# A change to a kernel

A Trainium2 kernel in Tile for eight cores. Each change is traced through the code before it is run; then its result is given, and at the end why.

## The inputs

From the reference program:

~~~python
D_MODEL = 1024
BATCH = 1
SEQ = 256
DEPTH = 2
CTX_LEN = 256
GRID_W = 64
N_HEADS = 8
HEAD_DIM = 64
ATT_W = N_HEADS * HEAD_DIM
WIN_ROWS = 8
WIN_COLS = 16
HY_W = 512
HY_ORDER = 2
HY_SHORT = 3
HY_EMB = 33
HY_BANDS = (HY_EMB - 1) // 2
HY_FILT = 64
HY_DECAY_TARGET = 1e-2
HY_FAST_PCT = 0.3
HY_SLOW_PCT = 1.5
HY_MAX_DECAY = math.log(HY_DECAY_TARGET) / HY_FAST_PCT
HY_MIN_DECAY = math.log(HY_DECAY_TARGET) / HY_SLOW_PCT
HY_DECAY_SHIFT = 0.05
PROJ_W = 3 * ATT_W + 3 * HY_W + 2 * D_MODEL
D_FF = 2816
N_EXPERTS = 8
TOP_K = 2
N_DENSE = (DEPTH + 1) // 2
N_MOE = DEPTH // 2
N_MOD = 6
EPS = 1e-6
kernel_name = "hybrid_na_hyena_moe_dit_block"
~~~

The reference program's inputs, by name, type and shape, before any split over the cores:

~~~text
x: bfloat16 [1, 256, 1024]
c: bfloat16 [1, 1024]
ctx: bfloat16 [1, 256, 1024]
c_ctx: bfloat16 [1024]
w_mod: bfloat16 [2, 1024, 6144]
b_mod: bfloat16 [2, 6144]
norm1_g: bfloat16 [2, 1024]
norm2_g: bfloat16 [2, 1024]
w_in: bfloat16 [2, 1024, 5120]
rpb: bfloat16 [2, 8, 15, 31]
hy_conv_w: bfloat16 [2, 3, 1536]
hy_conv_b: bfloat16 [2, 1536]
hy_w1: bfloat16 [2, 33, 64]
hy_b1: bfloat16 [2, 64]
hy_w2: bfloat16 [2, 64, 64]
hy_b2: bfloat16 [2, 64]
hy_w3: bfloat16 [2, 64, 1024]
hy_freq: bfloat16 [2, 2, 64]
hy_bias: bfloat16 [2, 2, 512]
w_pa: bfloat16 [2, 512, 1024]
w_pb: bfloat16 [2, 512, 1024]
w_o: bfloat16 [2, 1024, 1024]
ffn_w1: bfloat16 [1, 1024, 2816]
ffn_w3: bfloat16 [1, 1024, 2816]
ffn_w2: bfloat16 [1, 2816, 1024]
moe_router: bfloat16 [1, 1024, 8]
moe_w1: bfloat16 [1, 8, 1024, 2816]
moe_w3: bfloat16 [1, 8, 1024, 2816]
moe_w2: bfloat16 [1, 8, 2816, 1024]
final_g: bfloat16 [1024]
~~~

## The kernel

This version passes the check below. Parts that the changes do not touch are left out, as marked.

~~~python
import math
import numpy as np
import ml_dtypes
from concourse import mybir
import concourse.bass as bass
BF = mybir.dt.bfloat16
F32 = mybir.dt.float32
F16 = mybir.dt.float16
F32R = mybir.dt.float32r
ACT = mybir.ActivationFunctionType
ALU = mybir.AluOpType
AX = mybir.AxisListType
G8 = [list(range(8))]
EPS = 1e-6
C8 = ("core_a", "core_b", "hbm")
NEG = -1e30
FSET = {"fw1", "fw3", "fw2", "ysl", "ysc", "ogc", "mgc", "PTc", "cvb0c", "cvb1c", "cvb2c", "cvfc", "ztc",
        "ht1c", "ht2c", "hYc", "htfc", "hzc", "oc", "m1c", "m2c", "mc", "ft1l", "fs1l", "ft3l", "ft1c", "fs1c", "ft3c",
        "ffgl", "ffgc", "prc0", "prc1"}
def input_shard_spec():
    return {
        "c": (None, C8),
# ... lines 23 to 36 left out
def _bf(a):
    return np.ascontiguousarray(np.asarray(a, np.float32).astype(ml_dtypes.bfloat16))
def _h(a):
    return np.ascontiguousarray(np.asarray(a, np.float32).astype(np.float16))
def _f(a):
    return np.ascontiguousarray(np.asarray(a, np.float32))
# ... lines 43 to 51 left out
    pos = np.arange(256, dtype=np.float32)
# ... lines 53 to 58 left out
    win = np.exp(-dist[:, None] * rates[None, :]) + 0.05
    win = win.reshape(2, 128, 2, 8, 64).transpose(3, 1, 0, 2, 4).reshape(8, 128, 256)
# ... lines 61 to 65 left out
    ident = np.eye(128)
# ... lines 67 to 70 left out
def kernel(tc, ins, outs):
    from contextlib import ExitStack
    with ExitStack() as es:
        _body(tc, ins, outs, es)
def _body(tc, ins, outs, es):
    nc = tc.nc
    V, S, P, T = nc.vector, nc.scalar, nc.gpsimd, nc.tensor
    dma = nc.sync.dma_start
# ... lines 79 to 83 left out
    dpool = es.enter_context(tc.tile_pool(name="dr", bufs=1, space=bass.MemoryType.DRAM))
    pools = {}
    def mt(shape, dt=BF, name="t", tag=None, pool=None):
        tag = tag or name
        pool = pool or pools.get("F" if tag in FSET else None, pm)
        return pool.tile(shape, dt, name=name, tag=tag)
    def pt(name="mm", shape=(128, 512), dt=F32, bufs=5):
        return ps.tile(list(shape), dt, name=name, tag=name, bufs=bufs)
    def ptr(shape, dt=BF):
        return ps.tile(list(shape), dt, name="tr", tag="tr", bufs=3)
    epool_cm = tc.sbuf_pool(name="early", bufs=1)
    ep = epool_cm.__enter__()
    def et(shape, dt=BF, name="t"):
        return ep.tile(shape, dt, name=name, tag=name)
    adma = nc.scalar.dma_start
    PI = math.pi
    craw = et([128, 2], BF, "craw")
    dma(out=craw[:, 0:1], in_=ins["c"].rearrange("o p -> p o"))
    dma(out=craw[:, 1:2], in_=ins["c_ctx"].rearrange("(p o) -> p o", o=1))
    wmf = ins["w_mod"]
    def load_wm(i):
        t = ep.tile([128, 2048], BF, name=f"wm{i}", tag="wm", bufs=2)
        dma(out=t[:], in_=wmf[i // 3, :, (i % 3) * 2048:(i % 3 + 1) * 2048])
        return t
# ... lines 108 to 110 left out
    ident = blk[:, 0:128]
# ... lines 112 to 122 left out
        dma(out=xt[:, 2 * s:2 * s + 2, :], in_=ins[nm][0].rearrange("(t p) d -> p t d", p=128))
    dma(out=blh[:, 0:128], in_=dr["blh"][:, 0:128])
# ... lines 125 to 139 left out
    win = [et([128, 8, 640], BF, "win0"), mt([128, 8, 640], BF, "win1")]
    PIECES = [(0, 1536, 64), (64, 0, 64), (128, 2048, 64), (192, 512, 64), (256, 2560, 64), (320, 1024, 64),
              (384, 3072, 128), (512, 4096, 128)]
    def load_win(l):
        wv = ins["w_in"][l].rearrange("(k p) f -> p k f", p=128)
        for d0, s0, w in PIECES:
            dma(out=win[l][:, :, d0:d0 + w], in_=wv[:, :, bass.ds(pid * w + s0, w)])
    load_win(0)
    dma(out=blh[:, 128:896], in_=dr["blh"][:, 128:896])
    hw3b = et([128, 2, 64], BF, "hw3b")
    for l in range(2):
        dma(out=hw3b[l * 64:l * 64 + 64], in_=ins["hy_w3"][l].rearrange("k (o c) -> k o c", o=2)[:, :, bass.ds(pid * 64, 64)])
    cW = et([128, 2, 128], BF, "cW")
    dma(out=cW[:], in_=dr["cW"][bass.ds(pid, 1), :, :].rearrange("o p (t f) -> p (o t) f", t=2))
    hrow = et([28, 64], BF, "hrow")
    dma(out=hrow[0:18, :], in_=ins["hy_conv_w"].rearrange("l j (s c) -> (l j s) c", s=3)[:, bass.ds(pid * 64, 64)])
    dma(out=hrow[18:24, :], in_=ins["hy_conv_b"].rearrange("l (s c) -> (l s) c", s=3)[:, bass.ds(pid * 64, 64)])
    dma(out=hrow[24:28, :], in_=ins["hy_bias"].rearrange("l o c -> (l o) c")[:, bass.ds(pid * 64, 64)])
    rpd = dpool.tile([30, 64, 128], BF, name="rpd")
    dma(out=rpd[:, :, :], in_=rp[:].unsqueeze(1).to_broadcast([30, 64, 128]))
    cI = mt([96, 4, 256], F16, "cI")
    dma(out=cI[:], in_=dr["cI"][:, :].rearrange("p (q f) -> p q f", q=4))
    oh = mt([128, 8], F32, "oh")
    dma(out=oh[:], in_=dr["oh"][bass.ds(pid, 1), :, :].rearrange("o p e -> p (o e)"))
    xo = et([128, 4, 128], BF, "xo")
    for s, nm in enumerate(("x", "ctx")):
        dma(out=xo[:, 2 * s:2 * s + 2, :],
            in_=ins[nm][0].rearrange("(t p) d -> p t d", p=128)[:, :, bass.ds(pid * 128, 128)])
    bm = mt([128, 2, 2, 256], BF, "bm")
    def load_bm(l):
        for r in range(4):
            base = rpd[:, :, :]
            src = bass.AP(base.tensor, base.offset + (l * 15 + 7 - r) * 8192 + 63, [[127, 64], [8192, 4], [1, 64]])
            p0 = (r % 2) * 64
            dma(out=bm[p0:p0 + 64, l, r // 2, :].rearrange("p (i k) -> p i k", i=4), in_=src)
    load_bm(0)
    wpab = [None, None]
    wo = [None, None]
    def load_merge(l):
        wpab[l] = mt([128, 8, 128], BF, "wpab")
        wo[l] = mt([128, 8, 128], BF, "wo")
        dma(out=wpab[l][0:64], in_=ins["w_pb"][l].rearrange("(r c) f -> c r f", c=64))
        dma(out=wpab[l][64:128], in_=ins["w_pa"][l].rearrange("(r c) f -> c r f", c=64))
        dma(out=wo[l][:], in_=ins["w_o"][l].rearrange("(k p) f -> p k f", p=128))
    FT = [(0, 128), (128, 128), (256, 96)]
    def allgather(dst, src, pat="R p f -> S p R f", stream=None):
        with tc.collective(replica_groups=G8, shared_outs=[dst], sems=1, stream=stream) as cc:
            (recv,) = cc.sems
            inc = cc.remote_dma_broadcast_einops(dst, src, remote_sem=recv, repeat=pat)
            cc.wait_inc(recv, inc, acquire=[dst])
    def alltoall(dst, src, pat="R p S f -> S p R f", stream=None):
        with tc.collective(replica_groups=G8, shared_outs=[dst], sems=1, stream=stream) as cc:
            (recv,) = cc.sems
            inc = cc.remote_dma_broadcast_einops(dst, src, remote_sem=recv, rearrange=pat)
            cc.wait_inc(recv, inc, acquire=[dst])
    def tt(e, out, a, b, op):
        return e.tensor_tensor(out=out, in0=a, in1=b, op=op)
    def ts(e, out, a, s1, op0, s2=None, op1=None):
        if op1 is None:
            return e.tensor_scalar(out=out, in0=a, scalar1=s1, scalar2=None, op0=op0)
        return e.tensor_scalar(out=out, in0=a, scalar1=s1, scalar2=s2, op0=op0, op1=op1)
    def stt(out, a, sc, b, op0, op1):
        return V.scalar_tensor_tensor(out=out, in0=a, scalar=sc, in1=b, op0=op0, op1=op1)
    mhalf = mt([128, 1], F32, "mhalf")
    V.memset(mhalf[:], -0.5)
    def rpow(out, a):
        return P.tensor_tensor(out=out, in0=a, in1=mhalf[:].to_broadcast(list(a.shape)), op=ALU.pow)
    M, A, SUB = ALU.mult, ALU.add, ALU.subtract
    def act(out, in_, f, **kw):
        return S.activation(out, in_, f, **kw)
    onesq = mt([128, 128], BF, "onesq")
    V.memset(onesq[:], 1.0)
    ones16 = mt([128, 16], BF, "ones16")
    V.memset(ones16[:], 1.0 / 16384.0)
    identf = mt([128, 128], F32, "identf")
    onesr = mt([128, 128], F32R, "onesr")
    V.tensor_copy(onesr[:], onesq[:])
    PEE = mybir.EngineType.PE
    cs = mt([128, 2], F16, "cs")
    act(cs[:], craw[:], ACT.Silu)
    mp = pt()
    for j in range(16):
        T.matmul(mp[:, 2 * j:2 * j + 2], lhsT=wm0[:, j * 128:(j + 1) * 128], rhs=cs[:], start=True, stop=True)
    ms0 = et([128, 32], F32, "ms0")
    V.tensor_copy(ms0[:], mp[:, 0:32])
    mg0 = et([128, 8, 32], F32, "mg0")
    allgather(mg0[:], ms0[:])
    V.tensor_copy(identf[:], ident)
    trp = ptr([128, 128])
    T.transpose(trp[:], rows[:], ident)
    bT = mt([128, 128], F32, "bT")
    V.tensor_copy(bT[:], trp[:])
    h1 = et([128, 8, 512], F16, "h1")
    ss = mt([128, 4], F32, "ss")
    xn = et([128, 4, 1024], F16, "xn")
    scr = win[1][:].rearrange("p k f -> p (k f)")
    junk, junkv = scr[:, 0:1024], scr[:, 1024:2048]
    rs = mt([128, 4], F32, "rs")
    for s in (1, 0):
        q0, q1 = 2 * s, 2 * s + 1
        act(junk, xt[:, q0, :], ACT.Square, accum_out=ss[:, q0:q0 + 1])
        V.scalar_tensor_tensor(out=junkv, in0=xt[:, q1, :], scalar=1.0, in1=xt[:, q1, :], op0=M, op1=M,
                               accum_out=ss[:, q1:q1 + 1])
        c2 = slice(2 * s, 2 * s + 2)
        ts(V, rs[:, c2], ss[:, c2], 1.0 / 1024, M, EPS, A)
        rpow(rs[:, c2], rs[:, c2])
        for q in (q0, q1):
            ts(V, xn[:, q, :], xt[:, q, :], rs[:, q:q + 1], M)
    hfp = ptr([128, 4])
    T.transpose(hfp[:], hfrow[:], ident[0:4, 0:4])
    hf = mt([128, 4], F32, "hf")
    V.tensor_copy(hf[:], hfp[:])
    fb = mt([128, 2], F32, "fb")
    tt(V, fb[:], hf[:, 0:2], hf[:, 2:4], M)
    hw1 = et([33, 128], F32, "hw1")
    V.tensor_copy(hw1[:], hw1b[:].rearrange("k l f -> k (l f)"))
    hw2 = et([128, 128], F32, "hw2")
    V.tensor_copy(hw2[:], hw2b[:])
    def sine(dst, psrc, o):
        arg = et([128, 256], F32, "sarg")
        ts(V, arg[:], psrc, hf[:, 2 + o:3 + o], M, fb[:, o:o + 1], A)
        kk = et([128, 256], F32, "skk")
        ts(V, kk[:], arg[:], 1.0 / (2 * PI), M, 12582912.0, A)
        ts(V, kk[:], kk[:], 12582912.0, SUB, -2 * PI, M)
        tt(V, arg[:], arg[:], kk[:], A)
        ts(V, arg[:], arg[:], 3.1415925, ALU.min, -3.1415925, ALU.max)
        act(dst, arg[:], ACT.Sin)
# ... lines 267 to 276 left out
    V.tensor_reduce(out=red0[:], in_=mg0[:].rearrange("p r c -> p c r"), axis=AX.X, op=A)
# ... lines 278 to 301 left out
    HA = mt([96, 2, 2, 4, 64], F16, "HA")
    HB = mt([96, 2, 2, 4, 64], F16, "HB")
    def filters():
# ... lines 305 to 313 left out
        for l in range(2):
            p4 = pt()
            for q in range(4):
                for t2 in range(2):
                    T.matmul(p4[0:96, q * 128:(q + 1) * 128], lhsT=cF[:, t2, q * 96:(q + 1) * 96], rhs=hw[:, l, t2, :],
                             start=(t2 == 0), stop=(t2 == 1))
            pv = p4[0:96, :].rearrange("p (q o c) -> p o q c", q=4, o=2)
            for d in range(2):
                act(HA[:, l, :, 2 * d:2 * d + 2, :], pv[:, :, 0:2, :], ACT.Copy, scale=1.0 / 16)
            act(HB[:, l, :, 2:4, :], pv[:, :, 2:4, :], ACT.Copy, scale=1.0 / 16)
            act(HB[:, l, :, 0:2, :], pv[:, :, 2:4, :], ACT.Copy, scale=-1.0 / 16)
    def mask_bias(l):
        for qt in range(2):
            tt(V, bm[:, l, qt, :].rearrange("p (i k) -> p i k", i=4),
               bm[:, l, qt, :].rearrange("p (i k) -> p i k", i=4),
               cmask.unsqueeze(1).to_broadcast([128, 4, 64]), ALU.min)
    xres = [mt([128, 256], F32, "xr0"), mt([128, 256], F32, "xr1")]
    def own_x():
        for s in range(2):
            tp = ptr([128, 256])
            for q in range(2):
                T.transpose(tp[:, q * 128:(q + 1) * 128], xo[:, 2 * s + q, :], ident)
            act(xres[s][:], tp[:], ACT.Copy)
    ms1 = et([128, 160], F32, "ms1")
    mg1 = et([128, 8, 160], F32, "mg1")
    red1 = et([128, 160], F32, "red1")
    def mods_rest():
        mp2 = pt()
        n = 0
        for i in range(1, 6):
            w = load_wm(i)
            for j in range(16):
                T.matmul(mp2[:, 2 * n:2 * n + 2], lhsT=w[:, j * 128:(j + 1) * 128], rhs=cs[:], start=True, stop=True)
                n += 1
        V.tensor_copy(ms1[:], mp2[:, 0:160])
        allgather(mg1[:], ms1[:])
        V.tensor_reduce(out=red1[:], in_=mg1[:].rearrange("p r c -> p c r"), axis=AX.X, op=A)
        tt(V, Mod[:].rearrange("p l j s -> p (l j) s")[:, 16:96, :], red1[:].rearrange("p (j s) -> p j s", s=2),
           bT[:, 16:96].unsqueeze(2).to_broadcast([128, 80, 2]), A)
    def scale_q(l):
        ts(P, win[l][:, :, 64:128], win[l][:, :, 64:128], 0.125, M)
    def cw(l, j, s):
        i = (l * 3 + j) * 3 + s
        return hc[:, i:i + 1]
    def cb(l, s):
        return hc[:, 18 + 3 * l + s:19 + 3 * l + s]
    def hbias(l, o):
        return hc[:, 24 + 2 * l + o:25 + 2 * l + o]
    NAMES = ("l", "c")
    def proj(l, s, rhs, rstd, bias, full=True):
        n = NAMES[s]
        u = []
        for m in range(3):
            pp = pt()
            ut = mt([128, 256], F16, f"u{m}{n}")
            if full:
                for k in range(8):
                    T.matmul(pp[:, 0:256], lhsT=win[l][:, k, m * 128:(m + 1) * 128], rhs=rhs(k),
                             start=(k == 0), stop=(k == 7))
                sl = slice(0, 128)
            else:
                if m == 0:
                    u.append(None)
                    continue
                for k in range(8):
                    T.matmul(pp[64:128, 0:256], lhsT=win[l][:, k, m * 128 + 64:(m + 1) * 128], rhs=rhs(k),
                             start=(k == 0), stop=(k == 7))
                sl = slice(64, 128)
            if rstd is None:
                act(ut[sl, :], pp[sl, 0:256], ACT.Copy)
            else:
                tmp = mt([128, 256], F16, f"utmp{n}")
                tt(V, tmp[sl, :], pp[sl, 0:256], rstd[sl, :], M)
                ts(V, ut[sl, :], tmp[sl, :], bias[sl, m, s:s + 1], A)
            u.append(ut)
        g = []
        if full:
            for m in (3, 4):
                pp = pt()
                for k in range(8):
                    T.matmul(pp[:, 0:256], lhsT=win[l][:, k, m * 128:(m + 1) * 128], rhs=rhs(k),
                             start=(k == 0), stop=(k == 7))
                gt = mt([128, 256], F16, f"g{m}{n}")
                if rstd is None:
                    act(gt[:], pp[:, 0:256], ACT.Tanh, scale=0.5)
                else:
                    tmp = mt([128, 256], F32, f"gtmp{n}")
                    tt(V, tmp[:], pp[:, 0:256], rstd[:], M)
                    act(gt[:], tmp[:], ACT.Tanh, scale=0.5, bias=bias[:, m, s:s + 1])
                ts(V, gt[:], gt[:], 1.0, A, (1.0 / 32, 2.0)[m - 3], M)
                g.append(gt)
        return u, g
    def vtok(u2, s):
        n = NAMES[s]
        tp = ptr([128, 2, 64], F16)
        for q in range(2):
            T.transpose(tp[:, q, :], u2[64:128, q * 128:(q + 1) * 128], identh[64:128, 64:128])
        vt = mt([128, 2, 64], F16, f"vt{n}")
        act(vt[:], tp[:], ACT.Copy)
        return vt
    def attention(l, s, u, kv, o):
        n = NAMES[s]
        nk = len(kv)
        PT = mt([128, 2 * nk, 256], F16, f"PT{n}")
# ... lines 418 to 444 left out
    def hyena(l, s, u, o):
# ... lines 446 to 457 left out
        for od in range(2):
# ... lines 459 to 471 left out
            Y = mt([96, 4, 64], F16, f"hY{n}")
            tt(V, t1[:], up[0:96, 0:256], HA[:, l, od].rearrange("p q c -> p (q c)"), M)
            tt(V, t2_[:], up[0:96, 128:384], HB[:, l, od].rearrange("p q c -> p (q c)"), M)
            tt(V, Y[:].rearrange("p q c -> p (q c)"), t1[:], t2_[:], A)
            yp = pt()
            for q in range(4):
# ... lines 478 to 480 left out
            if od == 0:
                z2 = mt([64, 256], F16, f"hz{n}")
                tt(V, z2[:], tf[:], cv[1][:], M)
                zin = z2
            else:
                tt(V, o[0:64, :], tf[:], cv[2][:], M)
    def merge(l, s, o, g, gate):
        n = NAMES[s]
        og = mt([128, 8, 256], F16, f"og{n}")
        allgather(og[:], o[:], stream=n)
        pb, pa = pt(), pt()
        for r in range(8):
            T.matmul(pb[:, 0:256], lhsT=wpab[l][0:64, r, :], rhs=og[0:64, r, :], start=(r == 0), stop=(r == 7))
            T.matmul(pa[:, 0:256], lhsT=wpab[l][64:128, r, :], rhs=og[64:128, r, :], start=(r == 0), stop=(r == 7))
        m1 = mt([128, 256], F32, f"m1{n}")
        m2 = mt([128, 256], F32, f"m2{n}")
        m = mt([128, 256], F16, f"m{n}")
        tt(V, m1[:], g[0][:], pa[:, 0:256], M)
        tt(V, m2[:], g[1][:], pb[:, 0:256], M)
        tt(V, m[:], m1[:], m2[:], A)
        mg = mt([128, 8, 256], F16, f"mg{n}")
        allgather(mg[:], m[:], stream=n)
        pw = pt()
        for k in range(8):
            T.matmul(pw[:, 0:256], lhsT=wo[l][:, k, :], rhs=mg[:, k, :], start=(k == 0), stop=(k == 7))
        stt(xres[s][:], pw[:, 0:256], gate, xres[s][:], M, A)
    def send_x(s, scale):
        n = NAMES[s]
        xa = mt([128, 256], BF, f"xa{n}")
        ts(V, xa[:], xres[s][:], scale, M)
        sq = mt([128, 256], BF, f"sq{n}")
        act(sq[:], xres[s][:], ACT.Square)
        xg = mt([128, 8, 256], BF, f"xg{n}")
        allgather(xg[:], xa[:], stream=n)
        sp = pt()
        T.matmul(sp[0:16, 0:256], lhsT=ones16[:], rhs=sq[:], start=True, stop=True)
        sr = mt([16, 256], BF, f"sr{n}")
        V.tensor_copy(sr[:], sp[0:16, 0:256])
        sg = mt([128, 256], BF, f"sg{n}")
        allgather(sg[:], sr[:], pat="R p f -> S (R p) f", stream=n)
        rp_ = pt()
        for q in range(2):
            T.matmul(rp_[:, q:q + 1], lhsT=sg[:, q * 128:(q + 1) * 128], rhs=onesq[:, 0:1], start=True, stop=True)
        r2 = mt([128, 2], F32, f"r2{n}")
        ts(V, r2[:], rp_[:, 0:2], EPS, A)
        rpow(r2[:], r2[:])
        dgr = mt([128, 2, 128], F32R, f"dgr{n}", tag="dgr")
        for q in range(2):
            ts(V, dgr[:, q, :], identf[:], r2[:, q:q + 1], M)
        rb = pt()
        T.matmul(rb[:, 0:256], lhsT=onesr[:], rhs=dgr[:].rearrange("p q t -> p (q t)"), start=True, stop=True)
        rstd = mt([128, 256], F32, f"rstd{n}")
        act(rstd[:], rb[:, 0:256], ACT.Copy)
        return xg, rstd
    def ffn0(s, xg, rstd, bias):
        n = NAMES[s]
        gt = mt([128, 3, 256], BF, f"ffg{n}")
        for i, (o, w) in enumerate(FT):
            p1, p3 = pt(), pt()
            for k in range(8):
                T.matmul(p1[0:w, 0:256], lhsT=fw1[:, k, o:o + w], rhs=xg[:, k, :], start=(k == 0), stop=(k == 7))
            for k in range(8):
                T.matmul(p3[0:w, 0:256], lhsT=fw3[:, k, o:o + w], rhs=xg[:, k, :], start=(k == 0), stop=(k == 7))
            t1 = mt([128, 256], F32, f"ft1{n}")
            s1 = mt([128, 256], F32, f"fs1{n}")
            t3 = mt([128, 256], F32, f"ft3{n}")
            tt(V, t1[0:w, :], p1[0:w, 0:256], rstd[0:w, :], M)
            act(s1[0:w, :], t1[0:w, :], ACT.Silu, bias=bias[0:w, i, s:s + 1])
            tt(V, t3[0:w, :], p3[0:w, 0:256], rstd[0:w, :], M)
            stt(gt[0:w, i, :], t3[0:w, :], bias[0:w, 3 + i, s:s + 1], s1[0:w, :], A, M)
        ys = mt([128, 8, 256], BF, f"ys{n}")
        for d2 in range(4):
            pp = pt()
            for h in range(2):
                dk = 2 * d2 + h
                for i, (o, w) in enumerate(FT):
                    T.matmul(pp[:, h * 256:(h + 1) * 256], lhsT=fw2[0:w, i, dk * 128:(dk + 1) * 128],
                             rhs=gt[0:w, i, :], start=(i == 0), stop=(i == 2))
            dst = ys[:, 2 * d2:2 * d2 + 2, :].rearrange("p a b -> p (a b)")
            if d2 % 2 == 0:
                act(dst, pp[:], ACT.Copy)
            else:
                V.tensor_copy(dst, pp[:])
        yr = mt([128, 8, 256], BF, f"og{n}")
        alltoall(yr[:], ys[:], stream=n)
        pp = pt()
        for r in range(8):
            T.matmul(pp[:, 0:256], lhsT=ident, rhs=yr[:, r, :], start=(r == 0), stop=(r == 7))
        stt(xres[s][:], pp[:, 0:256], own(0, 5, s), xres[s][:], M, A)
    ownM = mt([128, 2, 6, 2], F32, "ownM")
    ownG = mt([128, 32 // 8, 1], F32, "ownG")
    def own(l, m, s):
        return ownM[:, l, m, s:s + 1]
    def bias_cols(w, cols, shift, name):
        bp = pt()
        for i, (wt, o, wd) in enumerate(cols):
            for k in range(8):
                T.matmul(bp[0:wd, 2 * i:2 * i + 2], lhsT=wt[:, k, o:o + wd], rhs=shift[:, k, :],
                         start=(k == 0), stop=(k == 7))
        b = mt([128, len(cols), 2], F32, name)
        nn = len(cols)
        V.memset(b[:], 0.0)
        for i, (wt, o, wd) in enumerate(cols):
            V.tensor_copy(b[0:wd, i, :], bp[0:wd, 2 * i:2 * i + 2])
        return b
    scale_q(0)
    hs = lambda s: (lambda k: h1[:, k, s * 256:(s + 1) * 256])
    uc, gc = proj(0, 1, hs(1), None, None)
    ul, gl = proj(0, 0, hs(0), None, None)
# ... lines 590 to 598 left out
    dma(out=rt[:], in_=ins["moe_router"][0])
    tmpo = et([128, 24, 8], F32, "tmpo")
    tt(V, tmpo[:].rearrange("p (a s) e -> p a s e", s=2),
       Mod[:].rearrange("p l (m k) s -> p (l m) s k", k=8),
       oh[:].unsqueeze(1).unsqueeze(1).to_broadcast([128, 12, 2, 8]), M)
    V.tensor_reduce(out=ownM[:].rearrange("p l m s -> p (l m s)"), in_=tmpo[:], axis=AX.X, op=A)
    tt(V, tmpo[:, 0:4, :], bT[:, 96:128].rearrange("p (a e) -> p a e", e=8),
       oh[:].unsqueeze(1).to_broadcast([128, 4, 8]), M)
    V.tensor_reduce(out=ownG[:].rearrange("p a o -> p (a o)"), in_=tmpo[:, 0:4, :], axis=AX.X, op=A)
    oA = mt([128, 3, 2], F32, "oA")
    for i, (l, m, gi) in enumerate(((0, 4, 2), (1, 1, 1), (1, 4, 3))):
        ts(V, oA[:, i, :], ownM[:, l, m, :], 1.0, A, ownG[:, gi, :], M)
    hg = mt([128, 2, 2], F32, "hg")
    for l in range(2):
        ts(V, hg[:, l, :], ownM[:, l, 2, :], 16.0, M)
    sh20 = mt([128, 8, 2], F16, "sh20")
    V.tensor_copy(sh20[:], Mod[:, 0, 24:32, :])
# ... lines 616 to 619 left out
    pools["F"] = fpool_cm.__enter__()
    fw1 = mt([128, 8, 352], BF, "fw1")
    fw3 = mt([128, 8, 352], BF, "fw3")
    fw2 = mt([128, 3, 1024], BF, "fw2")
    dma(out=fw1[:], in_=ins["ffn_w1"][0].rearrange("(k p) f -> p k f", p=128))
    dma(out=fw3[:], in_=ins["ffn_w3"][0].rearrange("(k p) f -> p k f", p=128))
    for i, (o, n) in enumerate(FT):
        dma(out=fw2[0:n, i, :], in_=ins["ffn_w2"][0, o:o + n, :])
    mw1 = mt([128, 8, 2816], BF, "mw1")
    mw3a = mt([128, 4, 2816], BF, "mw3a")
    w1v = ins["moe_w1"][0, 0].rearrange("(k p) f -> p k f", p=128)
    w3v = ins["moe_w3"][0, 0].rearrange("(k p) f -> p k f", p=128)
    for k in range(8):
        dma(out=mw1[:, k, :], in_=w1v[:, k, :])
    for k in range(4):
        dma(out=mw3a[:, k, :], in_=w3v[:, k, :])
    vc = vtok(uc[2], 1)
    vl = vtok(ul[2], 0)
    ol = mt([128, 256], F16, "ol")
    oc = mt([128, 256], F16, "oc")
    attention(0, 0, ul, [(ul[1], vl), (uc[1], vc)], ol)
    hyena(0, 0, ul, ol)
    attention(0, 1, uc, [(uc[1], vc)], oc)
    hyena(0, 1, uc, oc)
    bf0 = bias_cols(None, [(fw1, o, w) for o, w in FT] + [(fw3, o, w) for o, w in FT], sh20, "bf0")
    merge(0, 0, ol, gl, hg[:, 0, 0:1])
    merge(0, 1, oc, gc, hg[:, 0, 1:2])
    xs = [send_x(0, oA[:, 0, 0:1]), send_x(1, oA[:, 0, 1:2])]
    scale_q(1)
    for s in (0, 1):
        ffn0(s, xs[s][0], xs[s][1], bf0)
    load_merge(1)
    fpool_cm.__exit__(None, None, None)
    del pools["F"]
    lp = es.enter_context(tc.sbuf_pool(name="late", bufs=1, reuse_waits="tile"))
    mw3b = lp.tile([128, 4, 2816], BF, name="mw3b")
    for k in range(4):
        dma(out=mw3b[:, k, :], in_=w3v[:, 4 + k, :])
    mw2 = lp.tile([128, 22, 1024], BF, name="mw2")
    w2v = ins["moe_w2"][0, 0].rearrange("(k p) f -> p k f", p=128)
    for k in range(0, 22, 2):
        dma(out=mw2[:, k:k + 2, :], in_=w2v[:, k:k + 2, :])
    bp1 = bias_cols(None, [(win[1], m * 128, 128) for m in range(5)], sh11, "bp1")
    ts(V, bp1[:, 3:5, :], bp1[:, 3:5, :], 0.5, M)
    xs = [send_x(0, oA[:, 1, 0:1]), send_x(1, oA[:, 1, 1:2])]
    uc, _ = proj(1, 1, lambda k: xs[1][0][:, k, :], xs[1][1], bp1, full=False)
    ul, gl = proj(1, 0, lambda k: xs[0][0][:, k, :], xs[0][1], bp1)
    vc = vtok(uc[2], 1)
    vl = vtok(ul[2], 0)
    ol = mt([128, 256], F16, "ol")
    attention(1, 0, ul, [(ul[1], vl), (uc[1], vc)], ol)
    hyena(1, 0, ul, ol)
    merge(1, 0, ol, gl, hg[:, 1, 0:1])
    x3 = xres[0]
    sh2 = mt([128, 8], F32, "sh2")
    V.tensor_copy(sh2[:], Mod[:, 1, 24:32, 0])
    shb = mt([128, 128], BF, "shb")
    ts(V, shb[:], onesq[:], own(1, 3, 0), M)
    xa = mt([128, 256], BF, "xal")
    ts(V, xa[:], x3[:], oA[:, 2, 0:1], M)
    sq = mt([128, 256], BF, "sql")
    act(sq[:], x3[:], ACT.Square)
    rpp = pt()
    for q in range(2):
        T.matmul(rpp[:, q * 9:q * 9 + 8], lhsT=xa[:, q * 128:(q + 1) * 128], rhs=rt[:], start=True, stop=True)
        T.matmul(rpp[:, q * 9 + 8:q * 9 + 9], lhsT=sq[:, q * 128:(q + 1) * 128], rhs=onesq[:, 0:1], start=True, stop=True)
    T.matmul(rpp[:, 18:26], lhsT=shb[:], rhs=rt[:], start=True, stop=True)
    rl = mt([128, 26], F32, "rl")
    V.tensor_copy(rl[:], rpp[:, 0:26])
    rg = mt([128, 8, 26], F32, "rg")
    allgather(rg[:], rl[:], stream="l")
    tp = ptr([128, 2, 128])
    for q in range(2):
        T.transpose(tp[:, q, :], xa[:, q * 128:(q + 1) * 128], ident)
    xtk = mt([128, 256], BF, "xtk", tag="u0l")
    act(xtk[:], tp[:].rearrange("p a b -> p (a b)"), ACT.Copy)
    xtg = mt([128, 8, 2, 128], BF, "xgl")
    allgather(xtg[:].rearrange("p r a b -> p r (a b)"), xtk[:], stream="l")
    rr = mt([128, 26], F32, "rr")
    V.tensor_reduce(out=rr[:], in_=rg[:].rearrange("p r c -> p c r"), axis=AX.X, op=A)
    rstd = mt([128, 2], F32, "rst2")
    ssv = rr[:, 0:18].rearrange("p (t c) -> p t c", t=2)
    ts(V, rstd[:], ssv[:, :, 8], 1.0 / 1024, M, EPS, A)
    rpow(rstd[:], rstd[:])
    lg = mt([128, 2, 8], F32, "lg")
    m8 = mt([128, 2, 8], F32, "m8")
    lo = mt([128, 2], F32, "lo")
    l8 = mt([128, 2, 8], F32, "l8")
    for q in range(2):
        stt(lg[:, q, :], ssv[:, q, 0:8], rstd[:, q:q + 1], rr[:, 18:26], M, A)
        V.max(m8[:, q, :], lg[:, q, :])
    tt(V, l8[:], lg[:], oh[:].unsqueeze(1).to_broadcast([128, 2, 8]), M)
    V.tensor_reduce(out=lo[:], in_=l8[:], axis=AX.X, op=A)
    msk = mt([128, 2], F32, "msk")
    tt(V, msk[:], lo[:], m8[:, :, 1], ALU.is_ge)
    mskb = mt([128, 2], BF, "mskb")
    V.tensor_copy(mskb[:], msk[:])
    dd = mt([128, 2], F32, "dd")
    tt(V, dd[:], m8[:, :, 0], m8[:, :, 1], A)
    stt(dd[:], lo[:], 2.0, dd[:], M, SUB)
    gw = mt([128, 2], F32, "gw")
    act(gw[:], dd[:], ACT.Tanh, scale=0.5)
    ts(V, gw[:], gw[:], 0.5, M, 0.5, A)
    tt(V, gw[:], gw[:], msk[:], M)
    rm = mt([128, 2], F32, "rm")
    tt(V, rm[:], rstd[:], msk[:], M)
    cp = pt()
    T.matmul(cp[:, 0:1], lhsT=tri, rhs=mskb[:, 0:1], start=True, stop=True)
    T.matmul(cp[:, 1:2], lhsT=onesq[:], rhs=mskb[:, 0:1], start=True, stop=False)
    T.matmul(cp[:, 1:2], lhsT=tri, rhs=mskb[:, 1:2], start=False, stop=True)
    pos = mt([128, 2], F32, "pos")
    V.tensor_copy(pos[:], cp[:, 0:2])
    io = mt([128, 256], F32, "io", tag="dgr")
    P.iota(io[:], pattern=[[1, 256]], base=1, channel_multiplier=0, allow_small_or_imprecise_dtypes=True)
    Pg = mt([128, 2, 256], BF, "Pg", tag="rstdl")
    Pw = mt([128, 2, 256], BF, "Pw", tag="m1l")
    for q in range(2):
        ts(V, Pg[:, q, :], io[:], pos[:, q:q + 1], ALU.is_equal, rm[:, q:q + 1], M)
        ts(V, Pw[:, q, :], io[:], pos[:, q:q + 1], ALU.is_equal, gw[:, q:q + 1], M)
    NB = 2
    CB = 128
    hgT = mt([128, 8, CB], BF, "hgT", tag="PTl")
    sgt = mt([128, 4, CB], F32, "sgt", tag="wpab")
    gff = mt([128, 22, CB], BF, "gff", tag="win1")
    PwT = mt([128, NB, 256], BF, "PwT", tag="m2l")
    yg = mt([128, NB, 1024], BF, "yg", tag="mgl")
    for b in range(NB):
        bs = slice(b * CB, (b + 1) * CB)
        tp = ptr([128, 256])
        for q in range(2):
            T.transpose(tp[:, q * 128:(q + 1) * 128], Pw[:, q, bs], ident)
        act(PwT[:, b, :], tp[:], ACT.Copy)
        for k4 in range(2):
            pp = pt()
            for kk in range(4):
                k = 4 * k4 + kk
                for q in range(2):
                    T.matmul(pp[:, kk * CB:(kk + 1) * CB], lhsT=xtg[:, k, q, :], rhs=Pg[:, q, bs],
                             start=(q == 0), stop=(q == 1))
            tt(V, hgT[:, 4 * k4:4 * k4 + 4, :], pp[:].rearrange("p (k c) -> p k c", k=4),
               sh2[:, 4 * k4:4 * k4 + 4].unsqueeze(2).to_broadcast([128, 4, CB]), A)
        for f0 in range(0, 22, 4):
            nf = min(4, 22 - f0)
            p1, p3 = pt(), pt()
            for wi, pp in ((0, p1), (1, p3)):
                for fi in range(nf):
                    f = f0 + fi
                    for k in range(8):
                        wt = mw1[:, k] if wi == 0 else (mw3a[:, k] if k < 4 else mw3b[:, k - 4])
                        T.matmul(pp[:, fi * CB:(fi + 1) * CB], lhsT=wt[:, f * 128:(f + 1) * 128],
                                 rhs=hgT[:, k, :], start=(k == 0), stop=(k == 7))
            sv = sgt[:, 0:nf, :].rearrange("p a b -> p (a b)")
            act(sv, p1[:, 0:nf * CB], ACT.Silu)
            tt(V, gff[:, f0:f0 + nf, :].rearrange("p a b -> p (a b)"), sv, p3[:, 0:nf * CB], M)
        for h in range(2):
            pp = pt()
            for f in range(22):
                T.matmul(pp[:], lhsT=gff[:, f, :], rhs=mw2[:, f, h * 512:(h + 1) * 512], start=(f == 0), stop=(f == 21))
            act(yg[:, b, h * 512:(h + 1) * 512], pp[:], ACT.Copy)
    yt = mt([128, 8, 2, 128], BF, "ytm", tag="xgl")
    for q in range(2):
        for h in range(2):
            pp = pt()
            for b in range(NB):
                T.matmul(pp[:], lhsT=PwT[:, b, q * 128:(q + 1) * 128], rhs=yg[:, b, h * 512:(h + 1) * 512],
                         start=(b == 0), stop=(b == NB - 1))
            V.tensor_copy(yt[:, 4 * h:4 * h + 4, q, :], pp[:].rearrange("p (a b) -> p a b", a=4))
    yr = mt([128, 8, 256], BF, "ogl")
    alltoall(yr[:], yt[:].rearrange("p r a b -> p r (a b)"), stream="l")
    xp = pt()
    for q in range(2):
        T.transpose(xp[:, q * 128:(q + 1) * 128], x3[:, q * 128:(q + 1) * 128], identf[:])
    x3t = mt([128, 256], F32, "x3t", tag="gtmpl")
    act(x3t[:], xp[:, 0:256], ACT.Copy)
    dg = mt([128, 128], BF, "dg")
    dgl = mt([128, 128], F32, "dgl", tag="cvb2l")
    onesf = mt([128, 128], F32, "onesf", tag="cvb1l")
    V.memset(onesf[:], 1.0)
    ts(V, dgl[:], identf[:], own(1, 5, 0), M)
    gp = pt()
    T.matmul(gp[:, 0:128], lhsT=onesf[:], rhs=dgl[:], start=True, stop=True)
    grow = mt([128, 128], F32, "grow", tag="ht1l")
    act(grow[:], gp[:, 0:128], ACT.Copy)
    yp = pt()
    for r in range(8):
        T.matmul(yp[:, 0:256], lhsT=ident, rhs=yr[:, r, :], start=(r == 0), stop=(r == 7))
    yv = mt([128, 2, 128], F32, "yv", tag="cvfl")
    tt(V, yv[:], yp[:, 0:256].rearrange("p (a b) -> p a b", a=2), grow[:].unsqueeze(1).to_broadcast([128, 2, 128]), M)
    x4 = mt([128, 256], BF, "x4", tag="u1l")
    tt(V, x4[:], yv[:].rearrange("p a b -> p (a b)"), x3t[:], A)
    xf = mt([128, 8, 2, 128], BF, "xf", tag="mgl")
    allgather(xf[:].rearrange("p r a b -> p r (a b)"), x4[:], stream="l")
    gf = mt([128, 1024], BF, "gf", tag="HA")
    fg = ins["final_g"]
    dma(out=gf[:], in_=fg.rearrange("(o d) -> o d", o=1).to_broadcast([128, 1024]))
    fin = mt([128, 2, 1024], BF, "fin", tag="xgc")
    fss = mt([128, 2], F32, "fss")
    junk2 = mt([128, 1024], BF, "junk2", tag="bm")
    for q in range(2):
        act(junk2[:].rearrange("p (r d) -> p r d", r=8), xf[:, :, q, :], ACT.Square, accum_out=fss[:, q:q + 1])
    ts(V, fss[:], fss[:], 1.0 / 1024, M, EPS, A)
    rpow(fss[:], fss[:])
    ov = outs[0][0].rearrange("(t p) d -> p t d", p=128)
# ... lines 823 to 825 left out
        dma(out=ov[:, q, :], in_=fin[:, q, :])
~~~

## The check

Each version is built for the chip and then run in the instruction-level simulator with its race detector on. The run must end, and the outputs must be finite and agree with the reference within bounds. A version can fail by a data race, a semaphore race, a deadlock, NaN or inf, wrong values, a read of memory that it has not written, or a refusal by the build. The simulator fills memory that was never written with NaN and refuses most reads of bytes that still belong to an earlier tile. Tile gives a tile its slot at its first write; tiles of one tag take their slots in the order in which the code first writes them, while other ready work may be reordered; a deadlock over slots is found when the kernel is built. The race detector takes semaphore waits and drains, with what follows from them, as order. Queue order serves between TensorE's matmuls and transposes, except in the row-tile case below; on another engine it does not order a compute instruction's write after an earlier compute instruction's read, whatever the distance. It also counts as data races, when nothing orders them, two engines on one PSUM bank and 32-partition quadrant, reads included; two matmuls from different row tiles of one tiling mode into one bank and quadrant; and two Pool instructions in which different Q7 cores both read or both write the same 16 partitions, the cores being counted from each operand's start partition. A wait on an engine's compute instruction covers its earlier compute instructions. Most reads of SBUF or PSUM bytes last written under another tensor's name are refused, padding included.

## Change 1, to the kernel above

~~~diff
--- before.py
+++ after.py
@@ -182,11 +182,22 @@
         dma(out=wpab[l][64:128], in_=ins["w_pa"][l].rearrange("(r c) f -> c r f", c=64))
         dma(out=wo[l][:], in_=ins["w_o"][l].rearrange("(k p) f -> p k f", p=128))
     FT = [(0, 128), (128, 128), (256, 96)]
+    wq, wdone = [], []
+    info = mybir.DependencyInfo(mybir.DependencyClass.Sync, mybir.DependencyReason.DATA)
+    def wflush(n, gate):
+        for i in range(min(n, len(wq))):
+            d, src = wq.pop(0)
+            ins_ = dma(out=d, in_=src)
+            if len(wdone) > 1:
+                tc.add_manual_dep(ins_.ins, wdone[-2].ins.name, info, reason="weight queue")
+            if i < 2 and gate is not None:
+                tc.add_manual_dep(ins_.ins, gate.ins.name, info, reason="weight gate")
+            wdone.append(ins_)
     def allgather(dst, src, pat="R p f -> S p R f", stream=None):
         with tc.collective(replica_groups=G8, shared_outs=[dst], sems=1, stream=stream) as cc:
             (recv,) = cc.sems
             inc = cc.remote_dma_broadcast_einops(dst, src, remote_sem=recv, repeat=pat)
-            cc.wait_inc(recv, inc, acquire=[dst])
+            return cc.wait_inc(recv, inc, acquire=[dst])
     def alltoall(dst, src, pat="R p S f -> S p R f", stream=None):
         with tc.collective(replica_groups=G8, shared_outs=[dst], sems=1, stream=stream) as cc:
             (recv,) = cc.sems
@@ -209,8 +220,6 @@
         return S.activation(out, in_, f, **kw)
     onesq = mt([128, 128], BF, "onesq")
     V.memset(onesq[:], 1.0)
-    ones16 = mt([128, 16], BF, "ones16")
-    V.memset(ones16[:], 1.0 / 16384.0)
     identf = mt([128, 128], F32, "identf")
     onesr = mt([128, 128], F32R, "onesr")
     V.tensor_copy(onesr[:], onesq[:])
@@ -360,7 +369,7 @@
     def hbias(l, o):
         return hc[:, 24 + 2 * l + o:25 + 2 * l + o]
     NAMES = ("l", "c")
-    def proj(l, s, rhs, rstd, bias, full=True):
+    def proj(l, s, rhs, rstd, bias, full=True, gate=None):
         n = NAMES[s]
         u = []
         for m in range(3):
@@ -368,8 +377,10 @@
             ut = mt([128, 256], F16, f"u{m}{n}")
             if full:
                 for k in range(8):
-                    T.matmul(pp[:, 0:256], lhsT=win[l][:, k, m * 128:(m + 1) * 128], rhs=rhs(k),
-                             start=(k == 0), stop=(k == 7))
+                    mm = T.matmul(pp[:, 0:256], lhsT=win[l][:, k, m * 128:(m + 1) * 128], rhs=rhs(k),
+                                  start=(k == 0), stop=(k == 7))
+                if m == 0 and gate:
+                    gate(mm)
                 sl = slice(0, 128)
             else:
                 if m == 0:
@@ -506,23 +517,19 @@
         stt(xres[s][:], pw[:, 0:256], gate, xres[s][:], M, A)
     def send_x(s, scale):
         n = NAMES[s]
-        xa = mt([128, 256], BF, f"xa{n}")
-        ts(V, xa[:], xres[s][:], scale, M)
+        xa = mt([128, 258], BF, f"xa{n}")
         sq = mt([128, 256], BF, f"sq{n}")
         act(sq[:], xres[s][:], ACT.Square)
-        xg = mt([128, 8, 256], BF, f"xg{n}")
-        allgather(xg[:], xa[:], stream=n)
+        ts(V, xa[:, 0:256], xres[s][:], scale, M)
         sp = pt()
-        T.matmul(sp[0:16, 0:256], lhsT=ones16[:], rhs=sq[:], start=True, stop=True)
-        sr = mt([16, 256], BF, f"sr{n}")
-        V.tensor_copy(sr[:], sp[0:16, 0:256])
-        sg = mt([128, 256], BF, f"sg{n}")
-        allgather(sg[:], sr[:], pat="R p f -> S (R p) f", stream=n)
-        rp_ = pt()
         for q in range(2):
-            T.matmul(rp_[:, q:q + 1], lhsT=sg[:, q * 128:(q + 1) * 128], rhs=onesq[:, 0:1], start=True, stop=True)
+            T.matmul(sp[:, q:q + 1], lhsT=sq[:, q * 128:(q + 1) * 128], rhs=onesq[:, 0:1], start=True, stop=True)
+        V.tensor_copy(xa[:, 256:258], sp[:, 0:2])
+        xg = mt([128, 8, 258], BF, f"xg{n}")
+        wi = allgather(xg[:], xa[:], stream=n)
         r2 = mt([128, 2], F32, f"r2{n}")
-        ts(V, r2[:], rp_[:, 0:2], EPS, A)
+        V.tensor_reduce(out=r2[:], in_=xg[:, :, 256:258].rearrange("p r c -> p c r"), axis=AX.X, op=A)
+        ts(V, r2[:], r2[:], 1.0 / 1024, M, EPS, A)
         rpow(r2[:], r2[:])
         dgr = mt([128, 2, 128], F32R, f"dgr{n}", tag="dgr")
         for q in range(2):
@@ -531,16 +538,18 @@
         T.matmul(rb[:, 0:256], lhsT=onesr[:], rhs=dgr[:].rearrange("p q t -> p (q t)"), start=True, stop=True)
         rstd = mt([128, 256], F32, f"rstd{n}")
         act(rstd[:], rb[:, 0:256], ACT.Copy)
-        return xg, rstd
+        return xg[:, :, 0:256], rstd
     def ffn0(s, xg, rstd, bias):
         n = NAMES[s]
         gt = mt([128, 3, 256], BF, f"ffg{n}")
         for i, (o, w) in enumerate(FT):
             p1, p3 = pt(), pt()
             for k in range(8):
-                T.matmul(p1[0:w, 0:256], lhsT=fw1[:, k, o:o + w], rhs=xg[:, k, :], start=(k == 0), stop=(k == 7))
+                mm = T.matmul(p1[0:w, 0:256], lhsT=fw1[:, k, o:o + w], rhs=xg[:, k, :], start=(k == 0), stop=(k == 7))
             for k in range(8):
                 T.matmul(p3[0:w, 0:256], lhsT=fw3[:, k, o:o + w], rhs=xg[:, k, :], start=(k == 0), stop=(k == 7))
+            if s == 1 and i == 0:
+                wflush(12, mm)
             t1 = mt([128, 256], F32, f"ft1{n}")
             s1 = mt([128, 256], F32, f"fs1{n}")
             t3 = mt([128, 256], F32, f"ft3{n}")
@@ -629,10 +638,14 @@
     mw3a = mt([128, 4, 2816], BF, "mw3a")
     w1v = ins["moe_w1"][0, 0].rearrange("(k p) f -> p k f", p=128)
     w3v = ins["moe_w3"][0, 0].rearrange("(k p) f -> p k f", p=128)
+    HF = 1408
     for k in range(8):
-        dma(out=mw1[:, k, :], in_=w1v[:, k, :])
+        for h in range(2):
+            wq.append((mw1[:, k, h * HF:(h + 1) * HF], w1v[:, k, h * HF:(h + 1) * HF]))
     for k in range(4):
-        dma(out=mw3a[:, k, :], in_=w3v[:, k, :])
+        for h in range(2):
+            wq.append((mw3a[:, k, h * HF:(h + 1) * HF], w3v[:, k, h * HF:(h + 1) * HF]))
+    wflush(8, None)
     vc = vtok(uc[2], 1)
     vl = vtok(ul[2], 0)
     ol = mt([128, 256], F16, "ol")
@@ -654,16 +667,17 @@
     lp = es.enter_context(tc.sbuf_pool(name="late", bufs=1, reuse_waits="tile"))
     mw3b = lp.tile([128, 4, 2816], BF, name="mw3b")
     for k in range(4):
-        dma(out=mw3b[:, k, :], in_=w3v[:, 4 + k, :])
+        for h in range(2):
+            wq.append((mw3b[:, k, h * HF:(h + 1) * HF], w3v[:, 4 + k, h * HF:(h + 1) * HF]))
     mw2 = lp.tile([128, 22, 1024], BF, name="mw2")
     w2v = ins["moe_w2"][0, 0].rearrange("(k p) f -> p k f", p=128)
-    for k in range(0, 22, 2):
-        dma(out=mw2[:, k:k + 2, :], in_=w2v[:, k:k + 2, :])
+    for k in range(22):
+        wq.append((mw2[:, k, :], w2v[:, k, :]))
     bp1 = bias_cols(None, [(win[1], m * 128, 128) for m in range(5)], sh11, "bp1")
     ts(V, bp1[:, 3:5, :], bp1[:, 3:5, :], 0.5, M)
     xs = [send_x(0, oA[:, 1, 0:1]), send_x(1, oA[:, 1, 1:2])]
     uc, _ = proj(1, 1, lambda k: xs[1][0][:, k, :], xs[1][1], bp1, full=False)
-    ul, gl = proj(1, 0, lambda k: xs[0][0][:, k, :], xs[0][1], bp1)
+    ul, gl = proj(1, 0, lambda k: xs[0][0][:, k, :], xs[0][1], bp1, gate=lambda mm: wflush(20, mm))
     vc = vtok(uc[2], 1)
     vl = vtok(ul[2], 0)
     ol = mt([128, 256], F16, "ol")
@@ -727,8 +741,12 @@
     T.matmul(cp[:, 0:1], lhsT=tri, rhs=mskb[:, 0:1], start=True, stop=True)
     T.matmul(cp[:, 1:2], lhsT=onesq[:], rhs=mskb[:, 0:1], start=True, stop=False)
     T.matmul(cp[:, 1:2], lhsT=tri, rhs=mskb[:, 1:2], start=False, stop=True)
-    pos = mt([128, 2], F32, "pos")
-    V.tensor_copy(pos[:], cp[:, 0:2])
+    for q in range(2):
+        T.matmul(cp[:, 2:3], lhsT=onesq[:], rhs=mskb[:, q:q + 1], start=(q == 0), stop=(q == 1))
+    pos = mt([128, 3], F32, "pos")
+    V.tensor_copy(pos[:], cp[:, 0:3])
+    cnti = mt([1, 1], mybir.dt.int32, "cnti")
+    V.tensor_copy(cnti[:], pos[0:1, 2:3])
     io = mt([128, 256], F32, "io", tag="dgr")
     P.iota(io[:], pattern=[[1, 256]], base=1, channel_multiplier=0, allow_small_or_imprecise_dtypes=True)
     Pg = mt([128, 2, 256], BF, "Pg", tag="rstdl")
@@ -736,28 +754,27 @@
     for q in range(2):
         ts(V, Pg[:, q, :], io[:], pos[:, q:q + 1], ALU.is_equal, rm[:, q:q + 1], M)
         ts(V, Pw[:, q, :], io[:], pos[:, q:q + 1], ALU.is_equal, gw[:, q:q + 1], M)
-    NB = 2
-    CB = 128
-    hgT = mt([128, 8, CB], BF, "hgT", tag="PTl")
-    sgt = mt([128, 4, CB], F32, "sgt", tag="wpab")
-    gff = mt([128, 22, CB], BF, "gff", tag="win1")
-    PwT = mt([128, NB, 256], BF, "PwT", tag="m2l")
-    yg = mt([128, NB, 1024], BF, "yg", tag="mgl")
-    for b in range(NB):
-        bs = slice(b * CB, (b + 1) * CB)
+    hgT = mt([128, 8, 128], BF, "hgT", tag="PTl")
+    sgt = mt([128, 4, 128], F32, "sgt", tag="wpab")
+    gff = mt([128, 22, 128], BF, "gff", tag="win1")
+    PwT = mt([128, 256], BF, "PwT", tag="m2l")
+    yg = mt([128, 1024], BF, "yg", tag="mgl")
+    yt = mt([128, 8, 2, 128], BF, "ytm", tag="ogl")
+    def expert(lo, cb, first):
+        bs = slice(lo, lo + cb)
+        for k4 in range(2):
+            pp = pt()
+            pv = pp[:, 0:4 * cb].rearrange("p (k c) -> p k c", k=4)
+            for kk in range(4):
+                for q in range(2):
+                    T.matmul(pv[:, kk, :], lhsT=xtg[:, 4 * k4 + kk, q, :], rhs=Pg[:, q, bs],
+                             start=(q == 0), stop=(q == 1))
+            tt(V, hgT[:, 4 * k4:4 * k4 + 4, 0:cb], pv,
+               sh2[:, 4 * k4:4 * k4 + 4].unsqueeze(2).to_broadcast([128, 4, cb]), A)
         tp = ptr([128, 256])
         for q in range(2):
-            T.transpose(tp[:, q * 128:(q + 1) * 128], Pw[:, q, bs], ident)
-        act(PwT[:, b, :], tp[:], ACT.Copy)
-        for k4 in range(2):
-            pp = pt()
-            for kk in range(4):
-                k = 4 * k4 + kk
-                for q in range(2):
-                    T.matmul(pp[:, kk * CB:(kk + 1) * CB], lhsT=xtg[:, k, q, :], rhs=Pg[:, q, bs],
-                             start=(q == 0), stop=(q == 1))
-            tt(V, hgT[:, 4 * k4:4 * k4 + 4, :], pp[:].rearrange("p (k c) -> p k c", k=4),
-               sh2[:, 4 * k4:4 * k4 + 4].unsqueeze(2).to_broadcast([128, 4, CB]), A)
+            T.transpose(tp[0:cb, q * 128:(q + 1) * 128], Pw[:, q, bs], ident)
+        act(PwT[0:cb, :], tp[0:cb, :], ACT.Copy)
         for f0 in range(0, 22, 4):
             nf = min(4, 22 - f0)
             p1, p3 = pt(), pt()
@@ -766,25 +783,39 @@
                     f = f0 + fi
                     for k in range(8):
                         wt = mw1[:, k] if wi == 0 else (mw3a[:, k] if k < 4 else mw3b[:, k - 4])
-                        T.matmul(pp[:, fi * CB:(fi + 1) * CB], lhsT=wt[:, f * 128:(f + 1) * 128],
-                                 rhs=hgT[:, k, :], start=(k == 0), stop=(k == 7))
-            sv = sgt[:, 0:nf, :].rearrange("p a b -> p (a b)")
-            act(sv, p1[:, 0:nf * CB], ACT.Silu)
-            tt(V, gff[:, f0:f0 + nf, :].rearrange("p a b -> p (a b)"), sv, p3[:, 0:nf * CB], M)
+                        mm = T.matmul(pp[:, fi * cb:(fi + 1) * cb], lhsT=wt[:, f * 128:(f + 1) * 128],
+                                      rhs=hgT[:, k, 0:cb], start=(k == 0), stop=(k == 7))
+            if first and f0 == 0:
+                wflush(99, mm)
+            act(sgt[:, 0:nf, 0:cb], p1[:, 0:nf * cb].rearrange("p (f c) -> p f c", c=cb), ACT.Silu)
+            tt(V, gff[:, f0:f0 + nf, 0:cb], sgt[:, 0:nf, 0:cb], p3[:, 0:nf * cb].rearrange("p (f c) -> p f c", c=cb), M)
         for h in range(2):
             pp = pt()
             for f in range(22):
-                T.matmul(pp[:], lhsT=gff[:, f, :], rhs=mw2[:, f, h * 512:(h + 1) * 512], start=(f == 0), stop=(f == 21))
-            act(yg[:, b, h * 512:(h + 1) * 512], pp[:], ACT.Copy)
-    yt = mt([128, 8, 2, 128], BF, "ytm", tag="xgl")
-    for q in range(2):
+                T.matmul(pp[0:cb, :], lhsT=gff[:, f, 0:cb], rhs=mw2[:, f, h * 512:(h + 1) * 512],
+                         start=(f == 0), stop=(f == 21))
+            act(yg[0:cb, h * 512:(h + 1) * 512], pp[0:cb, :], ACT.Copy)
         for h in range(2):
-            pp = pt()
-            for b in range(NB):
-                T.matmul(pp[:], lhsT=PwT[:, b, q * 128:(q + 1) * 128], rhs=yg[:, b, h * 512:(h + 1) * 512],
-                         start=(b == 0), stop=(b == NB - 1))
-            V.tensor_copy(yt[:, 4 * h:4 * h + 4, q, :], pp[:].rearrange("p (a b) -> p a b", a=4))
-    yr = mt([128, 8, 256], BF, "ogl")
+            for q in range(2):
+                pp = pt()
+                T.matmul(pp[:], lhsT=PwT[0:cb, q * 128:(q + 1) * 128], rhs=yg[0:cb, h * 512:(h + 1) * 512],
+                         start=True, stop=True)
+                d = yt[:, 4 * h:4 * h + 4, q, :]
+                pv = pp[:].rearrange("p (a b) -> p a b", a=4)
+                if not first:
+                    tt(V, d, pv, d, A)
+                elif q:
+                    act(d, pv, ACT.Copy)
+                else:
+                    V.tensor_copy(d, pv)
+    EC = 96
+    cnt = nc.values_load(cnti[0:1, 0:1], engines=[mybir.EngineType.PE, mybir.EngineType.DVE, mybir.EngineType.Activation],
+                         min_val=0, max_val=256)
+    expert(0, EC, True)
+    with tc.If(cnt > EC):
+        expert(EC, 128, False)
+        expert(EC + 128, 128 - EC, False)
+    yr = mt([128, 8, 256], BF, "yrl", tag="xgl")
     alltoall(yr[:], yt[:].rearrange("p r a b -> p r (a b)"), stream="l")
     xp = pt()
     for q in range(2):
~~~

### Trace

1. Hunks in order, no judgement.
- `wq`, `wdone`, `info`, `wflush`: a host-side list of weight DMAs with manual dependencies.
- `allgather` returns the `wait_inc` result.
- `ones16` goes.
- `proj` gains `gate`, called after the m = 0 matmuls.
- `send_x`: `xa` becomes [128, 258], `xg` [128, 8, 258]; `sr`, `sg`, `rp_` and one allgather go.
- `ffn0`: `wflush(12, mm)` at s = 1, i = 0.
- `mw1`, `mw3a`, `mw3b`, `mw2` loads are queued (16 + 8 + 8 + 22), with `wflush(8, None)` first and `wflush(20, mm)` in the layer-1 `proj`.
- Routing: `cp[:, 2:3]`, `pos` [128, 3], `cnti` int32.
- Expert: function `expert(lo, cb, first)`, `wflush(99, mm)`, `values_load`, `tc.If`; `yt` moves to tag `ogl`, `yr` to tag `xgl`.

2. Weight queue by hand. After the layer-0 appends `wq` holds 24. `wflush(8)` issues `mw1` k = 0..3. `wflush(12, mm)` issues `mw1` k = 4..7 (8) and `mw3a` k = 0, 1 (4), leaving 4. Appending 8 and 22 gives 34. `wflush(20, mm)` issues `mw3a` k = 2, 3 (4), all of `mw3b` (8) and `mw2` rows 0..7 (8), leaving 14. `wflush(99, mm)` issues rows 8..21.

Could a reader be traced before its writer? The f0 = 0 trip reads `mw1`, `mw3a`, `mw3b`, all issued by then. `mw2` is first read at `for h in range(2)`, after the whole f0 loop, and the last flush sits inside the f0 = 0 trip. Each half of 1408 pairs with the other to 2816, so every column is written. No read precedes its write.

3. Could the manual dependencies make a cycle? At the third DMA `wdone` has 2 entries and `wdone[-2]` is the first; the DMA appended as number j waits on number j-2. All named instructions are earlier in the trace. The gates name a matmul already emitted, and only i = 0 and 1 need one, since i = 2 waits on i = 0 and i = 3 on i = 1.

For the gate in `ffn0`, the matmul reads `fw1` and `xg`, whose DMA and collective come earlier. For the gate in `proj`, the matmul reads `win[1]` and `xs[0][0]`; `win[1]` is not produced by any queued weight DMA. For the last, the matmul `mm` reads `mw3a`/`mw3b`, whose DMAs sit in the preceding flush, and the DMAs behind it write `mw2`, which that matmul does not read. Every edge points backwards, so no circular wait on SP follows.

4. Does the delayed first write upset slots? `mw3b` and `mw2` belong to `lp`, opened after `fpool_cm.__exit__`; their first writes are traced after that, and the old occupants' last readers (`ffn0` for `fw1`, `fw2`, `ffgl`) do not wait on them. `mw1` and `mw3a` are the only tiles of their tags in the printed lines. That closes it.

5. `send_x` arithmetic. `sq` is [128 channels, 256 tokens]. `T.matmul(sp[:, q:q + 1], lhsT=sq[:, q * 128:(q + 1) * 128], rhs=onesq[:, 0:1]` gives out [128 tokens, 1], K = 128. Columns 0 and 1 each have start and stop; the second start clears bits, not data, as the Trainium skill's PSUM page says, so column 0 survives. The copy fills `xa[:, 256:258]`, the `ts` fills 0:256, so all 258 columns are written before the broadcast.

Each core contributes its 128 channels; the reduce over r sums 8 cores to 1024 channels, then `1.0 / 1024, M, EPS, A`. The old path summed 16 identical rows of 1/16384 from 8 cores, the same mean. The bf16 rounding of each partial was there too. The reduction writes F32, so accumulation is not low precision.

6. Consumers of the wider `xg`. The return value is `xg[:, :, 0:256]`, indexed `[:, k, :]` in `ffn0` and `proj`; rows start at k*516 bytes, a multiple of 2. Tag `xgl` grows from 4096 to 4128 bytes; `xtg` and the new `yr` need 4096, and `fin` on `xgc` also 4096. Removal of `sr` and `sg` for both streams outweighs the growth, so space is not in question. The later `xal` of 256 fits the 258 slot. The removed waits belonged to the `sg` collective alone, and `rstd` now depends on the `xg` wait through the reduce. No printed line still uses `ones16`; the partly omitted functions cannot be seen.

7. Routing count. Column 2 of `cp` starts after column 1's group has stopped; q = 0 and q = 1 with the all-ones matrix sum all 256 masks in every partition. 0..256 is exact in fp32, and `cnti` gets an exact integer from `pos[0:1, 2:3]`, written by the copy of three columns. `min_val=0, max_val=256` covers the range.

8. Expert coverage. `expert(0, 96)` takes slots 1..96. With cnt > 96, `expert(96, 128)` takes columns 96..223 and `expert(224, 32)` takes 224..255. `Pg` and `Pw` have 256 columns, so the last slice ends at 256. For cnt at most 96 the later columns of `Pw` match no selected token, hence skipping is exact. Cores may branch differently; is a collective inside? No: `alltoall` follows the If, so a core never misses one.

9. Partial tiles. First trip, cb = 96: `pv` is 4*96 = 384 columns, one bank; `hgT[:, :, 0:96]` written, read by `rhs=hgT[:, k, 0:cb]`. `p1` holds nf*96 columns and the Silu reads exactly those; nf is 4 five times, then 2. `gff[:, f, 0:cb]` gives M = 96, and `pp[0:cb, :]` is read on those partitions. `tp[0:cb, ...]` is written by two transposes and copied on the same 96. The last matmul has K = 96 from partition 0. At cb = 128, `pp` is full at 512. At cb = 32, K = 32 also starts at partition 0, so its row position is 0. No NaN columns are read.

10. Could row tiles clash in one bank? `merge` uses 0:64 and 64:128 into separate `pb` and `pa`, unchanged; the expert uses start row 0 everywhere. PSUM tags keep 5 + 3 = 8 banks.

11. `yt` updates. First call: h, q each write `yt[:, 4h:4h+4, q, :]`, by ACT for q = 1 and DVE for q = 0; all 8 blocks by 2 are covered. Second and third: `tt(V, d, pv, d, A)` has one PSUM and one SBUF input, legal for VectorE, and it rewrites the same elements in place. Does the ACT-to-DVE order exist? Both access tile `yt`, which gets tracked dependencies. The If holds PE, DVE and ACT instructions only, the three engines named in `values_load`. How the builder balances semaphores on the untaken path is not printed.

12. Moved tags. `yt` on `ogl` follows `og` of the last merge, whose matmuls precede it. `yr` on `xgl` follows `xtg`, read by the `T.matmul(pv[:, kk, :]...)` lines, including those inside the If; receipt there must follow the branch. `shared_outs=[dst]` names `yr`, so its slot claim comes after `xtg`'s last accessors. `yg` on `mgl` is now 2048 bytes in a 4096-byte slot, and `xf` follows it. Sizes for `hgT` (2048 on `PTl`), `gff` (5632 on `win1`) and `PwT` (512 on `m2l`) fit.

13. Weighing. No fault established. The riskiest new access is the remote write into `yr` in `xgl` after `xtg`'s conditional readers; it closes through `shared_outs=[dst]` and the slot release. The remaining risk is the If across three engines and the manual DMA edges, where the builder's behaviour is not shown. The forecast is that this version should pass.

Verdict before the run: it passes the check (chance of passing: 76 in 100).

### Result

The version passed the check.

## Why change 1 passed

A near version produced NaN or inf:

~~~text
concourse.bass_interp.WorkerFailure: Worker process crashed during simulation: 5 (exit code 1), 6 (exit code 1), 7 (exit code 1)
Worker 5 raised bass_rust.NonfiniteError: xal_1070 has 1 nan elements, 0.0030048076923076925%
(The other workers' errors are in this exception's `raised`, and on stderr.)
~~~

From that version to this one:

~~~diff
--- before.py
+++ after.py
@@ -518,5 +518,5 @@
     def send_x(s, scale):
         n = NAMES[s]
-        xa = mt([128, 260], BF, f"xa{n}")
+        xa = mt([128, 258], BF, f"xa{n}")
         sq = mt([128, 256], BF, f"sq{n}")
         act(sq[:], xres[s][:], ACT.Square)
@@ -525,9 +525,9 @@
         for q in range(2):
             T.matmul(sp[:, q:q + 1], lhsT=sq[:, q * 128:(q + 1) * 128], rhs=onesq[:, 0:1], start=True, stop=True)
-        V.tensor_copy(xa[:, 256:260].bitcast(F32), sp[:, 0:2])
-        xg = mt([128, 8, 260], BF, f"xg{n}")
+        V.tensor_copy(xa[:, 256:258], sp[:, 0:2])
+        xg = mt([128, 8, 258], BF, f"xg{n}")
         wi = allgather(xg[:], xa[:], stream=n)
         r2 = mt([128, 2], F32, f"r2{n}")
-        V.tensor_reduce(out=r2[:], in_=xg[:, :, 256:260].bitcast(F32).rearrange("p r c -> p c r"), axis=AX.X, op=A)
+        V.tensor_reduce(out=r2[:], in_=xg[:, :, 256:258].rearrange("p r c -> p c r"), axis=AX.X, op=A)
         ts(V, r2[:], r2[:], 1.0 / 1024, M, EPS, A)
         rpow(r2[:], r2[:])
~~~

The delicate place is the two sum columns appended to the bf16 tile `xa`. `V.tensor_copy(xa[:, 256:258], sp[:, 0:2])` converts each fp32 partial sum to one bf16 number, so every element of the tile is finite under its own dtype. The `ts` line fills columns 0 to 255 and the reduce reads the same two columns as bf16.

The near version wrote `xa[:, 256:260].bitcast(F32)`: two fp32 words laid over four bf16 elements. The message names `xal_1070` with 1 NaN element, 0.0030048 per cent. A [128, 260] tile has 33280 elements, and 1/33280 is that percentage, so the tile was judged as bf16. One 16-bit half of a stored fp32 word then reads as a NaN when its exponent bits are all ones with a nonzero mantissa; that the low half was hit is likely, since a finite fp32's upper half cannot show that exponent. The consumer that tripped is likely `allgather(xg[:], xa[:], stream=n)`, which takes `xa` as bf16; the message does not name the access.

The deciding rule comes from the message: where a tile is taken as bf16, as `xa` was here, finiteness is judged in bf16. Whether the near version's values would be right on a chip is not run.

The trace in hindsight. The forecast was right. Step 5 decided it: all 258 columns are written as numbers, and the partials were bf16 before too (`sr` was BF). It did not ask how those bytes are typed when broadcast, the near version's fault. Step 3 has one false phrase: "the matmul `mm` reads `mw3a`/`mw3b`". The last `mm` has wi = 1, k = 7, so it reads only `mw3b[:, 3]` among the weights; its edge still points backwards. The other counts hold: 8 + 12 + 20 + 14 = 54 queued loads, 4128 bytes for `xgl`. Step 11 left the builder's If handling open. The pass settles that it builds; whether the arm ran is not printed.

To carry over. When side values are packed into a tile that a collective sends, check that every element is finite in the dtype in which the tile is sent; fp32 words bitcast into a bf16 tile can read as NaN in this check.
